# A change to a kernel

A Trainium2 kernel in Tile for eight cores. Each change is traced through the code before it is run; then its result is given, and at the end why.

## The inputs

From the reference program:

~~~python
D_MODEL = 1024
BATCH = 1
SEQ = 256
DEPTH = 2
MEM_LEN = 256
HEAD_DIM = D_MODEL // 16
H_NA = 6
H_DIL = 6
H_MEM = 4
W_NA = H_NA * HEAD_DIM
W_DIL = H_DIL * HEAD_DIM
W_MEM = H_MEM * HEAD_DIM
MIX_WIDTH = W_NA + W_DIL + W_MEM
IN_WIDTH = 3 * W_NA + 3 * W_DIL + W_MEM
GRID_W = 64
NA_KH = 8
NA_KW = 16
NA_QROWS = 2
RPB_H = 2 * NA_KH - 1
RPB_W = 2 * NA_KW - 1
DIL_CFG = ((128, 1), (512, 4), (2048, 16))
DIL_QBLOCK = 128
ROPE_THETA = 10000.0
D_FF = 2816
N_EXPERTS = 8
TOP_K = 2
D_FF_EXPERT = 3584
MOE_BLOCK = 256
N_DENSE = (DEPTH + 1) // 2
N_MOE = DEPTH // 2
RMS_EPS = 1e-6
NEG_INF = -1e30
kernel_name = "hybrid_na_dilated_mem_moe_encoder"
_drawn_inputs = setup_float32
def setup_float32(seed: int = 0) -> dict:
    key = jax.random.key(0)
    ks = jax.random.split(key, 24)
    f32 = jnp.float32
    def nrm(k, shape, scale):
        return jax.random.normal(k, shape, f32) * scale
    def gain(k, shape):
        return 1.0 + 0.05 * jax.random.normal(k, shape, f32)
    return {
        "x": nrm(ks[0], (BATCH, SEQ, D_MODEL), 1.0),
        "mem": nrm(ks[1], (BATCH, MEM_LEN, D_MODEL), 1.0),
        "g_attn": gain(ks[2], (DEPTH, D_MODEL)),
        "w_in": nrm(ks[3], (DEPTH, D_MODEL, IN_WIDTH), D_MODEL ** -0.5),
        "g_qk_na": gain(ks[4], (DEPTH, 2, HEAD_DIM)),
        "rpb_na": nrm(ks[5], (DEPTH, H_NA, RPB_H, RPB_W), 0.1),
        "g_qk_dil": gain(ks[6], (DEPTH, 2, HEAD_DIM)),
        "g_mem": gain(ks[7], (DEPTH, D_MODEL)),
        "w_mem_kv": nrm(ks[8], (DEPTH, D_MODEL, 2 * W_MEM), D_MODEL ** -0.5),
        "g_qk_mem": gain(ks[9], (DEPTH, 2, HEAD_DIM)),
        "g_out": gain(ks[10], (DEPTH, MIX_WIDTH)),
        "w_out": nrm(ks[11], (DEPTH, MIX_WIDTH, D_MODEL), MIX_WIDTH ** -0.5),
        "g_ffn": gain(ks[12], (DEPTH, D_MODEL)),
        "w_gate_dense": nrm(ks[13], (N_DENSE, D_MODEL, D_FF), D_MODEL ** -0.5),
        "w_up_dense": nrm(ks[14], (N_DENSE, D_MODEL, D_FF), D_MODEL ** -0.5),
        "w_down_dense": nrm(ks[15], (N_DENSE, D_FF, D_MODEL), D_FF ** -0.5),
        "w_router": nrm(ks[16], (N_MOE, D_MODEL, N_EXPERTS), D_MODEL ** -0.5),
        "w_gate_moe": nrm(ks[17], (N_MOE, N_EXPERTS, D_MODEL, D_FF_EXPERT), D_MODEL ** -0.5),
        "w_up_moe": nrm(ks[18], (N_MOE, N_EXPERTS, D_MODEL, D_FF_EXPERT), D_MODEL ** -0.5),
        "w_down_moe": nrm(ks[19], (N_MOE, N_EXPERTS, D_FF_EXPERT, D_MODEL), D_FF_EXPERT ** -0.5),
    }
def setup_float32(seed=0):
    import zlib
    import numpy as np
    out = dict(_drawn_inputs(seed))
    spreads = {}
    factors = {}
    for name, (base, spread) in spreads.items():
        noise = np.random.default_rng([zlib.crc32(name.encode()), seed]).standard_normal(out[name].shape)
        drawn = base * np.exp(spread * noise) if base else spread * noise
        out[name] = __import__('jax').numpy.asarray(drawn.astype(out[name].dtype))
    for name, factor in factors.items():
        out[name] = (out[name] * factor).astype(out[name].dtype)
    return out
def setup_inputs():
    return {k: jnp.asarray(v).astype(jnp.bfloat16) for k, v in setup_float32(0).items()}
~~~

## The kernel

This version passes the check below. Parts that the changes do not touch are left out, as marked.

~~~python
import numpy as np
import ml_dtypes
import concourse.bass as bass
from concourse import mybir
A = mybir.AluOpType
AF = mybir.ActivationFunctionType
AX = mybir.AxisListType
BF = mybir.dt.bfloat16
F32 = mybir.dt.float32
I32 = mybir.dt.int32
U32 = mybir.dt.uint32
ALL = ("core_a", "core_b", "hbm")
EPS = 1e-6
def input_shard_spec():
    return {
        "w_out": (None, None, ALL),
        "w_gate_dense": (None, None, ALL),
        "w_up_dense": (None, None, ALL),
        "w_down_dense": (None, ALL, None),
        "w_router": (None, ALL, None),
        "w_gate_moe": (None, None, None, ALL),
        "w_up_moe": (None, None, None, ALL),
        "w_down_moe": (None, None, ALL, None),
    }
def _tables():
    bf = ml_dtypes.bfloat16
    p = np.arange(128)
    ident = np.eye(128)
# ... lines 29 to 39 left out
    rope = np.zeros((3, 128, 512), np.float32)
# ... lines 41 to 44 left out
    NEG = -1e30
# ... lines 46 to 65 left out
    flg = np.zeros((8, 128, 4), np.float32)
# ... lines 67 to 70 left out
def kernel(tc, ins, outs):
    nc = tc.nc
    pe, act, dve, pool, sp = nc.tensor, nc.scalar, nc.vector, nc.gpsimd, nc.sync
# ... lines 74 to 79 left out
    pid = nc.partition_id()
    slot = (pid * 11) // 64
    typ = (pid * 11) // 32
    qoff = pid * 128 + typ * 768
    koff = nc.s_assert_within(qoff - slot * 1152 + 384, 384, 2048)
    moff = nc.s_assert_within((pid - typ * 3) * 128 * slot, 0, 128)
# ... lines 86 to 91 left out
    cur = {}
    def ps():
        return cur["pp"].tile([128, 512], F32, name="ps")
    def ct(shape, dt, name):
        return cp.tile(shape, dt, name=name)
    hist = []
    SYNC = mybir.DependencyInfo(mybir.DependencyClass.Sync, mybir.DependencyReason.DATA)
    def stream(out, in_, depth=2, cond=None):
        r = sp.dma_start(out=out, in_=in_) if cond is None else sp.dma_start(out=out, in_=in_, cond=cond)
        r = getattr(r, "ins", r)
        if depth and len(hist) >= depth:
            tc.add_manual_dep(r, hist[-depth].name, SYNC, reason="bounded number of weight loads in flight")
        hist.append(r)
    NOSYNC = mybir.DependencyInfo(mybir.DependencyClass.NoSync, mybir.DependencyReason.DATA)
    def table(name, after=None):
        r = act.preload_act_table_set(name)
        if after is not None:
            tc.add_manual_dep(getattr(r, "ins", r), getattr(after, "ins", after).name, NOSYNC, reason="table switch point")
        return r
    wgu, wd, wh = {}, {}, {}
    def alloc_w(e, pl, off=None):
        kw = lambda o: {} if off is None else {"offset": off + o}
        wgu[e] = pl.tile([128, 8, 896], BF, name=f"wgu{e}", **kw(0))
        wd[e] = pl.tile([128, 3, 1024], BF, name=f"wd{e}", **kw(14336))
    def load_w(e):
        g = ins["w_gate_moe"][0, e].rearrange("(k p) f -> p k f", p=128)
        u = ins["w_up_moe"][0, e].rearrange("(k p) f -> p k f", p=128)
        a = 448 * (e % 2)
        stream(wgu[e][:, :, a:a + 448], g)
        stream(wgu[e][:, :, 448 - a:896 - a], u)
        b = 64 * (1 - e % 2)
        stream(wd[e][:], ins["w_down_moe"][0, e, b:b + 384].rearrange("(k p) d -> p k d", p=128))
        if e % 2 == 0:
            stream(wh[e][64:128], ins["w_down_moe"][0, e, 0:64], depth=3)
            stream(wh[e][0:64], ins["w_down_moe"][0, e + 1, 384:448], depth=3)
    cst = ct([128, 640], BF, "cst")
    ident, flip, tri, blk, swp = (cst[:, i * 128:(i + 1) * 128] for i in range(5))
    identf = ct([128, 128], F32, "identf")
    onesf = ct([128, 128], F32, "onesf")
    onesb = ct([128, 128], BF, "onesb")
    epsb = ct([128, 128], BF, "epsb")
    bufA_ = ct([128, 8, 130], F32, "bufA")
    bufB_ = ct([128, 8, 130], F32, "bufB")
    KV1_ = ct([128, 2, 8, 130], F32, "KV1")
    bufA, bufB, KV1 = (b[:].bitcast(BF) for b in (bufA_, bufB_, KV1_))
    bufC = bufA[:, :, 0:256]
    KV1r = KV1.rearrange("p s k f -> p (s k f)").rearrange("p (r f) -> p r f", r=8)[:, :, 0:512]
    e6s = ct([128, 8, 18], F32, "e6s")
    xall = ct([128, 8, 768], BF, "xall")
    h3 = ct([128, 2, 128], F32, "h3")
    hT3 = ct([128, 256], F32, "hT3")
    wrg = ct([128, 8], F32, "wrg")
    gown = ct([128, 8], F32, "gown")
    epst = ct([128, 1], F32, "epst")
    eps1 = ct([128, 1], F32, "eps1")
    def rsqrt(o, i, scale):
        act.activation(o, i, AF.Ln, bias=eps1[:, 0:1], scale=scale)
        return act.activation(o, o, AF.Exp, scale=-0.5)
    for e in (0, 2, 4):
        wh[e] = wh[e + 1] = wp.tile([128, 1024], BF, name=f"wh{e}")
# ... lines 152 to 154 left out
    OA, OB, OC = 0, 22656, 22656 + 23552
    ov = lambda shape, dt, name, off: ovp.tile(shape, dt, name=name, offset=off)
    gfr = ct([128, 128], BF, "gfr")
    warm = ct([128, 512], BF, "warm")
    def warmup(n):
        w = ps()
        for _ in range(n):
            pe.matmul(w[:], lhsT=warm[:, 0:128], rhs=warm[:], start=True, stop=True)
    with tc.collective(replica_groups=[list(range(8))],
                       shared_outs=[bufA_[:], bufB_[:], KV1_[:], e6s[:], xall[:, :, 0:512]], sems=9) as cc:
        sems = list(cc.sems)
        def gather(i, dst, src):
            cc.remote_dma_broadcast_einops(dst, src, remote_sem=sems[i], repeat="R p f -> S p R f")
            cc.wait_inc(sems[i], 16, acquire=[dst])
        def alltoall(i, dst, src):
            cc.remote_dma_broadcast_einops(dst, src, remote_sem=sems[i], rearrange="R p S f -> S p R f")
            cc.wait_inc(sems[i], 16, acquire=[dst])
        with tc.sbuf_pool(name="early", bufs=1) as ep, tc.tile_pool(name="psum", bufs=8, space=bass.MemoryType.PSUM) as cur["pp"]:
            def et(shape, dt, name):
                return ep.tile(shape, dt, name=name)
            dve.memset(warm[:], 0.0)
            dve.memset(epst[:], 64 * EPS * EPS)
            dve.memset(eps1[:], EPS)
            warmup(8)
            table("natural_log_exp_and_others")
            xn = ov([128, 2, 2, 1024], BF, "xn", OA)
            KV0 = ov([128, 2, 8, 260], BF, "KV0", OA + 8192)
            WS = [ov([128, 8, 3, 128], BF, "WS0", OA + 16512), ov([128, 8, 3, 128], BF, "WS1", OC)]
            Wgu = ov([128, 8, 2, 352], BF, "Wgu", OB)
            Wdd = ov([128, 3, 1024], BF, "Wdd", OB + 11264)
            Wo = [ov([128, 8, 128], BF, "Wo0", OB + 17408), ov([128, 8, 128], BF, "Wo1", OC + 6144)]
            msgC = ov([128, 8, 2, 128], BF, "msgC", OB + 19456)
            bias = ov([128, 2, 2, 256], BF, "bias", OC + 8192)
            rp = ov([128, 2, 2, 2, 256], BF, "rp", OC + 10240)
            B2 = ov([128, 2, 2, 2, 256], BF, "B2", OC + 14336)
            ra = [ov([128, 2, 2, 256], BF, f"ra{l}", OC + 18432 + 2048 * l) for l in range(2)]
            act.dma_start(out=cst[:], in_=cst_d[:, :])
            for t in range(2):
                (act if t else sp).dma_start(out=xn[:, 0, t], in_=x[0, t * 128:(t + 1) * 128, :])
            grow = et([64, 128], BF, "grow")
            for i, n in enumerate(("g_attn", "g_mem", "g_ffn", "g_out")):
                act.dma_start(out=grow[16 * i:16 * i + 16], in_=ins[n].rearrange("l (k p) -> (l k) p", p=128))
            pool.memset(xn[:, 1], 0.0)
            wi = ins["w_in"].rearrange("l (k p) c -> l p k c", p=128)
            wm = ins["w_mem_kv"].rearrange("l (k p) c -> l p k c", p=128)
            def load_attn(l, depth):
                if l == 0:
                    stream(xn[:, 1], mem[0].rearrange("(t p) d -> p t d", p=128), depth, cond=pid >= 6)
                stream(WS[l][:, :, 0, :], wi[l, :, :, bass.ds(qoff, 128)], depth)
                for i in range(2):
                    stream(WS[l][:, :, 1 + i, :], wm[l, :, :, bass.ds(moff + 256 * i, 128)], depth, cond=pid >= 6)
                    stream(WS[l][:, :, 1 + i, :], wi[l, :, :, bass.ds(koff + 384 * i, 128)], depth, cond=pid < 6)
            load_attn(0, 0)
            grq = et([12, 128], BF, "grq")
            for i, n in enumerate(("g_qk_na", "g_qk_dil", "g_qk_mem")):
                pool.dma_start(out=grq[4 * i:4 * i + 4, 0:64], in_=ins[n].rearrange("l i d -> (l i) d"))
                pool.dma_start(out=grq[4 * i:4 * i + 4, 64:128], in_=ins[n].rearrange("l i d -> (l i) d"))
            sel = et([12, 4], BF, "sel")
            pool.dma_start(out=sel[:], in_=sel_d[bass.ds(typ, 1), :, :].rearrange("a p f -> (a p) f"))
            flg = et([128, 4], F32, "flg")
            pool.dma_start(out=flg[:], in_=flg_d[bass.ds(pid, 1), :, :].rearrange("a p f -> (a p) f"))
            rope = et([128, 512], BF, "rope")
# ... lines 217 to 219 left out
            hoff = nc.s_assert_within(pid - typ * 3, 0, 2) * 930
            def load_rpb(l):
                for r in range(4):
                    for hh in range(2):
                        base = rpv[bass.ds(hoff + (l * 2790 + hh * 465 + (7 - r) * 31 + 15 - 63), 1)]
                        src = bass.AP(tensor=base.tensor, offset=base.offset, ap=[[1, 64], [31, 4], [1, 64]])
                        pool.dma_start(out=rp[(r % 2) * 64:(r % 2) * 64 + 64, l, r // 2, hh, :].rearrange("p (a b) -> p a b", a=4), in_=src)
# ... lines 227 to 246 left out
            SS = [et([128, 2, 2], F32, f"SS{l}") for l in range(2)]
            gT = et([128, 64], F32, "gT")
            def transposes(s):
                pts = []
                for k4 in range(0, 8, 4):
                    pt = ps()
                    ptb = pt[:].bitcast(BF).rearrange("p (k t c) -> p k t c", k=4, t=2)
                    for k in range(4):
                        for t in range(2):
                            pe.transpose(ptb[:, k, t, :], xn[:, s, t, (k4 + k) * 128:(k4 + k + 1) * 128], ident)
                    pts.append(pt)
                return pts
            def evac(pts, s, l):
                dst = (KV0, KV1)[l]
                for k in range(8):
                    src = pts[k // 4][:].bitcast(BF)[:, (k % 4) * 256:(k % 4 + 1) * 256]
                    c = 16 * s + l * 8 + k
                    if k % 2:
                        act.activation(dst[:, s, k, 0:256], src, AF.Copy, scale=gT[:, c:c + 1])
                    else:
                        dve.tensor_scalar(dst[:, s, k, 0:256], src, gT[:, c:c + 1], None, A.mult)
# ... lines 268 to 281 left out
            pool.tensor_copy(xresf[:], xres[:])
            for s_ in range(2):
                for t in range(2):
                    act.activation(sq[:], xn[:, s_, t, :], AF.Square, accum_out=SS[0][:, s_, t:t + 1])
            def rope_tables(l):
                for i in range(2):
                    dve.tensor_scalar(ra[l][:, :, i, :], rope[:].rearrange("p (a t) -> p a t", a=2), gqk[:, l * 2 + i:l * 2 + i + 1], None, A.mult)
            def bias_tables(l):
                for hh in range(2):
                    dve.scalar_tensor_tensor(B2[:, l, :, hh, :], rp[:, l, :, hh, :], flg[:, 1:2], bias[:, 1], A.mult, A.add)
            rope_tables(0)
            vz = et([128, 2, 384], BF, "vz")
            pool.memset(vz[:], 0.0)
            def transposed_msg(h, msg, gcol):
                st = msg[:, 256:260].bitcast(F32)
                scr = et([128, 2, 128], BF, "scr_msg")
                pt = ps()
                for t in range(2):
                    pe.transpose(pt[:, t * 128:(t + 1) * 128], h[:, t, :], identf[:])
                    act.activation(scr[:, t], h[:, t, :], AF.Square, accum_out=st[:, t:t + 1])
                dve.tensor_scalar(msg[:, 0:256], pt[:, 0:256], gcol, None, A.mult)
                return pt
            def stats_sum(buf, n):
                return buf[:, :, 256:260].bitcast(F32).rearrange("p r t -> p t r")
            def attention(l, KV, eidx):
                Ssel = et([128, 2], F32, f"Ssel{l}")
# ... lines 308 to 310 left out
                for i in range(2):
                    pj = ps()
                    for k in range(8):
                        rhs = KV[:, 0, k, 0:256] if i == 0 else KV[:, bass.ds(slot, 1), k, 0:256].rearrange("p a f -> p (a f)")
                        pe.matmul(pj[:, 0:256], lhsT=WS[l][:, k, i, :], rhs=rhs, start=(k == 0), stop=(k == 7))
                    pps.append(pj)
                qks = []
                t1 = et([128, 2, 256], BF, "t1")
# ... lines 319 to 325 left out
                for i in range(2):
# ... lines 327 to 336 left out
                    pe.matmul(pr2[:, 0:256], lhsT=swp, rhs=t2[:, i], start=False, stop=True)
                    act.activation(Rq[:, i], pr[:, 256:512], AF.Ln, bias=epst[:, 0:1])
                    act.activation(Rq[:, i], Rq[:, i], AF.Exp, scale=-0.5)
                    dve.tensor_tensor(qk[:, i * 256:(i + 1) * 256], pr2[:, 0:256], Rq[:, i], A.mult)
                bias_tables(l)
                pv = ps()
                rv = et([128, 2], F32, "rv")
                rsqrt(rv[:], Ssel[:], 1 / 1024)
                for t in range(2):
                    for k in range(8):
                        pe.matmul(pv[:, t * 128:(t + 1) * 128], lhsT=KV[:, bass.ds(slot, 1), k, t * 128:(t + 1) * 128].rearrange("p a f -> p (a f)"), rhs=WS[l][:, k, 2, :], start=(k == 0), stop=(k == 7))
                for t in range(2):
                    act.activation(vz[:, t].rearrange("p (h s) -> p h s", s=192)[:, :, 0:64], pv[:, t * 128:(t + 1) * 128].rearrange("p (h s) -> p h s", h=2), AF.Copy, scale=rv[:, t:t + 1])
                psc = [ps() for _ in range(2)]
                for hh in range(2):
                    for t in range(2):
# ... lines 353 to 355 left out
                for t in range(2):
                    for hh in range(2):
                        o = psc[hh][:, t * 256:(t + 1) * 256]
                        hs = slice(hh * 64, hh * 64 + 64)
                        pe.matmul(o, lhsT=qk[hs, t * 128:(t + 1) * 128], rhs=qk[hs, 256:512], start=False, stop=(t == 1))
                PT = et([128, 2, 2, 2, 128], BF, "PT")
                for hh in range(2):
                    mx = et([128, 2], F32, f"mx{hh}")
                    ls = et([128, 2], F32, f"ls{hh}")
                    P = et([128, 2, 256], BF, f"P{hh}")
                    dve.tensor_reduce(mx[:], psc[hh][:].rearrange("p (t k) -> p t k", t=2), AX.X, A.max, negate=True)
# ... lines 367 to 386 left out
                act.activation(sqo[:], po[:, 0:256], AF.Square)
                pst = ps()
                for t in range(2):
                    pe.matmul(pst[:, t:t + 1], lhsT=sqo[:, t * 128:(t + 1) * 128], rhs=onesb[:, 0:1], start=True, stop=True)
                dve.tensor_scalar(msg[:, 256:260].bitcast(F32), pst[:, 0:2], flg[:, 0:1], None, A.mult)
                gather(eidx, bufA_[:], msg_[:])
                if l == 0:
                    dve.tensor_scalar(wrg[:], wr[:], gown[:, 2:3], None, A.mult)
                    dve.tensor_copy(SS[1][:, 1], SS[0][:, 1])
                    evac(transposes(1), 1, 1)
                    load_rpb(1)
                    rope_tables(1)
                warmup(8)
                st = bufA[:, :, 256:260].bitcast(F32)
                gs = et([128, 2, 3], F32, "gs")
                dve.tensor_reduce(gs[:, :, 0:2], st[:, 0:6].rearrange("p (g r) t -> p t g r", r=3), AX.X, A.add)
                dve.tensor_tensor(gs[:, :, 2], st[:, 6, :], st[:, 7, :], A.add)
                rsqrt(gs[:].rearrange("p t g -> p (t g)"), gs[:].rearrange("p t g -> p (t g)"), 1.0)
# ... lines 405 to 415 left out
            alloc_w(3, ovp, OA)
            load_w(3)
            msgB_ = et([128, 130], F32, "msgB")
            msgB = msgB_[:].bitcast(BF)
            transposed_msg(h1, msgB, gown[:, 0:1])
            gather(1, bufB_[:], msgB_[:])
            warmup(10)
            sB = et([128, 2], F32, "sB")
            dve.tensor_reduce(sB[:], stats_sum(bufB, 8), AX.X, A.add)
            table("silu_and_others", after=rsqrt(sB[:], sB[:], 1 / 1024))
            dgf = et([128, 2, 128], F32, "dgf")
            prb = ps()
# ... lines 428 to 430 left out
                pe.matmul(prb[:, t * 128:(t + 1) * 128], lhsT=onesf[:], rhs=dgf[:, t], start=True, stop=True)
            RB = et([128, 256], F32, "RB")
            dve.tensor_copy(RB[:], prb[:, 0:256])
            aT = et([128, 3, 256], BF, "aT")
            for m in range(3):
                n = 128 if m < 2 else 96
                pgu = ps()
                for i in range(2):
                    for k in range(8):
                        pe.matmul(pgu[0:n, i * 256:(i + 1) * 256], lhsT=Wgu[:, k, i, m * 128:m * 128 + n], rhs=bufB[:, k, 0:256], start=(k == 0), stop=(k == 7))
                gg = et([128, 256], F32, f"gg")
                dve.tensor_tensor(gg[0:n], pgu[0:n, 0:256], RB[0:n], A.mult)
                sg = et([128, 256], BF, f"sg{m}")
                last = act.activation(sg[0:n], gg[0:n], AF.Silu)
# ... lines 445 to 469 left out
            warmup(10)
            dve.tensor_reduce(SS[1][:, 0], stats_sum(KV1[:, 0], 8), AX.X, A.add)
            attention(1, KV1, 4)
            alloc_w(5, ovp, OC)
            load_w(5)
            mE = ct([128, 2, 9], F32, "mE")
            pt = ps()
            scr = et([128, 2, 128], BF, "scr_msg")
            for t in range(2):
                pe.transpose(pt[:, t * 128:(t + 1) * 128], h3[:, t, :], identf[:])
                act.activation(scr[:, t], h3[:, t, :], AF.Square, accum_out=mE[:, t, 8:9])
            dve.tensor_copy(hT3[:], pt[:, 0:256])
            pl = ps()
            for t in range(2):
                pe.matmul(pl[:, t * 8:(t + 1) * 8], lhsT=hT3[:, t * 128:(t + 1) * 128], rhs=wrg[:], start=True, stop=True)
            dve.tensor_copy(mE[:, :, 0:8], pl[:, 0:16].rearrange("p (t e) -> p t e", t=2))
            gather(5, e6s[:], mE[:].rearrange("p t j -> p (t j)"))
        with tc.sbuf_pool(name="moe", bufs=1) as mp, tc.tile_pool(name="psg", bufs=1, space=bass.MemoryType.PSUM) as pg4, tc.tile_pool(name="psm", bufs=4, space=bass.MemoryType.PSUM) as cur["pp"]:
            pgs = [pg4.tile([128, 512], F32, name=f"pgu{i}") for i in range(4)]
            for p_ in pgs:
                dve.memset(p_[:], 0.0)
            def mt(shape, dt, name):
                return mp.tile(shape, dt, name=name)
            L = mt([128, 2, 9], F32, "L")
            dve.tensor_reduce(L[:].rearrange("p t j -> p (t j)"), e6s[:].rearrange("p r j -> p j r"), AX.X, A.add)
            rr = mt([128, 2], F32, "rr")
            rsqrt(rr[:], L[:, :, 8], 1 / 1024)
            io8 = mt([128, 8], F32, "io8")
            pool.iota(io8[:], pattern=[[1, 8]], base=0, channel_multiplier=0, allow_small_or_imprecise_dtypes=True)
            io512 = mt([128, 512], F32, "io512")
            pool.iota(io512[:], pattern=[[1, 512]], base=0, channel_multiplier=0, allow_small_or_imprecise_dtypes=True)
            m8 = mt([128, 2, 8], F32, "m8")
            i8 = mt([128, 2, 8], U32, "i8")
            idx = mt([128, 2, 2], F32, "idx")
            M = mt([128, 2, 2, 8], BF, "M")
            MS = mt([128, 2, 8], BF, "MS")
            XS = mt([128, 2, 8], BF, "XS")
            X1 = mt([128, 2, 8], BF, "X1")
            for t in range(2):
                dve.max(m8[:, t], L[:, t, 0:8])
                dve.max_index(i8[:, t], m8[:, t], L[:, t, 0:8])
            dve.tensor_copy(idx[:], i8[:, :, 0:2])
            for t in range(2):
                for j in range(2):
                    dve.tensor_scalar(M[:, t, j], io8[:], idx[:, t, j:j + 1], None, A.is_equal)
                dve.tensor_tensor(MS[:, t], M[:, t, 0], M[:, t, 1], A.add)
                dve.tensor_scalar(X1[:, t], io8[:], idx[:, t, 0:1], None, A.is_gt)
                dve.scalar_tensor_tensor(XS[:, t], io8[:], idx[:, t, 1:2], X1[:, t], A.is_gt, A.add)
            pp1 = ps()
            for t in range(2):
                o = pp1[:, t * 8:(t + 1) * 8]
# ... lines 521 to 540 left out
            S = mt([128, 2, 2, 512], BF, "S")
            for t in range(2):
                for j in range(2):
                    dve.tensor_scalar(S[:, t, j], io512[:], pos[:, t, j:j + 1], None, A.is_equal)
            un = mt([128, 2, 128], BF, "un")
            for t in range(2):
                dve.scalar_tensor_tensor(un[:, t], h3[:, t], rr[:, t:t + 1], gfr[:], A.mult, A.mult)
            px = ps()
            for n, (t, j) in enumerate(((0, 0), (0, 1), (1, 0), (1, 1))):
                pe.matmul(px[:], lhsT=un[:, t], rhs=S[:, t, j], start=(n == 0), stop=(n == 3))
            mX = mt([128, 512], BF, "mX")
            dve.tensor_copy(mX[:], px[:])
            gather(6, xall[:, :, 0:512], mX[:])
            warmup(12)
            pool.memset(xall[:, :, 512:768], 0.0)
            ge = mt([128, 2], F32, "ge")
            g2 = mt([128, 2], F32, "g2")
# ... lines 558 to 564 left out
            SG = mt([128, 2, 512], BF, "SG")
            SGT = mt([128, 2, 4, 128], BF, "SGT")
            def scatter_matrix():
                for t in range(2):
                    dve.tensor_scalar(SG[:, t], S[:, t, 0], g1[:, t:t + 1], None, A.mult)
                    dve.scalar_tensor_tensor(SG[:, t], S[:, t, 1], g2[:, t:t + 1], SG[:, t], A.mult, A.add)
                    pt = ps()
                    for s in range(4):
                        pe.transpose(pt[:].bitcast(BF)[:, s * 128:(s + 1) * 128], SG[:, t, s * 128:(s + 1) * 128], ident)
                    dve.tensor_copy(SGT[:, t].rearrange("p s q -> p (s q)"), pt[:].bitcast(BF)[:, 0:512])
            WHY = "a count of tokens per expert, 256 at most and 512 in all"
            starts = {}
            B = lambda v, lo, hi: nc.s_assert_within(v, lo, hi, skip_runtime_bounds_check_because=WHY)
# ... lines 578 to 599 left out
            SR = lambda eng, a, e: a.shape_from_register(eng.shape_register(e))
            xes = [mt([128, 8, 256], BF, f"xe{i}") for i in range(2)]
            def fetch(e):
                dve.tensor_copy(xes[e % 2][:], xall[:, :, bass.ds(starts[dve, e], 256)])
            def gate_up(e):
                xe, ae = (xes[e % 2] if e else xall[:, :, 0:256]), aes[e % 2]
                H = (slice(0, 64), slice(64, 128))
                where = {}
                for b, pair in enumerate(((0, 3), (1, 4), (2, 5), (6,))):
                    for i, j in enumerate(pair):
                        where[j] = pgs[b][:, i * 256:(i + 1) * 256]
                        for k in range(8):
                            pe.matmul(SR(pe, where[j], e), lhsT=wgu[e][:, k, j * 128:(j + 1) * 128], rhs=SR(pe, xe[:, k, :], e), start=(k == 0), stop=(k == 7))
                even = e % 2 == 0
                for m in range(4):
                    sg = sgs[m % 2]
                    if even:
                        ups, chunks = where[m + 3], ((0,) if m == 0 else (2 * m - 1, 2 * m))
                        gat = lambda c: (where[c // 2], c % 2)
                        part = slice(64, 128) if m == 0 else slice(0, 128)
                    else:
                        ups, chunks = where[m], ((6,) if m == 3 else (2 * m, 2 * m + 1))
                        gat = lambda c: (where[(c + 7) // 2], (c + 1) % 2)
                        part = slice(0, 64) if m == 3 else slice(0, 128)
                    for c in chunks:
                        t_, h_ = gat(c)
                        act.activation(SR(act, sg[H[1 - h_]], e), SR(act, t_[H[h_]], e), AF.Silu)
                    dve.tensor_tensor(ae[part, m], sg[part], ups[part], A.mult)
            def down(e):
                ae = aes[e % 2]
                for d in range(8):
                    if d % 2 == 0:
                        pd = ps()
                    for m in range(4):
                        pe.matmul(SR(pe, pd[:, (d % 2) * 256:(d % 2 + 1) * 256], e), lhsT=(wh[e][:] if m == 3 * (e % 2) else wd[e][:, m - 1 + e % 2])[:, d * 128:(d + 1) * 128], rhs=SR(pe, ae[:, m, :], e), start=(m == 0), stop=(m == 3))
                    if d % 2:
                        eng = act if d % 4 == 1 else dve
                        a, b = (SR(eng, v, 8 + e) for v in (ye[:, d - 1:d + 1], pd[:].rearrange("p (d n) -> p d n", d=2)))
                        if eng is act:
                            act.activation(a, b, AF.Copy)
                        else:
                            dve.tensor_copy(a, b)
                eng = dve if e == 7 else pool
                eng.tensor_copy(yall[:, :, bass.ds(starts[eng, e], 256)], ye)
            fetch(1)
            for e in range(9):
                if e < 8:
                    if e >= 6:
                        wgu[e], wd[e], wh[e] = wgu[e - 6], wd[e - 6], wh[0]
                        load_w(e)
                    gate_up(e)
                    if e + 2 < 8:
                        fetch(e + 2)
                if e == 0:
                    scatter_matrix()
                if e >= 1:
                    down(e - 1)
            alltoall(7, KV1r, yall[:, :, 0:512])
            warmup(16)
            pys = ps()
            for s in range(4):
                for r in range(8):
                    pe.matmul(pys[:, s * 128:(s + 1) * 128], lhsT=KV1r[:, r, s * 128:(s + 1) * 128], rhs=ident, start=(r == 0), stop=(r == 7))
            ys = mt([128, 4, 128], BF, "ys")
            dve.tensor_copy(ys[:].rearrange("p s f -> p (s f)"), pys[:])
            pf = ps()
            for t in range(2):
                for s in range(4):
                    pe.matmul(pf[:, t * 128:(t + 1) * 128], lhsT=SGT[:, t, s, :], rhs=ys[:, s, :], start=(s == 0), stop=(s == 3))
            mF = mt([128, 256], BF, "mF")
            dve.tensor_tensor(mF[:], pf[:, 0:256], h3[:].rearrange("p t f -> p (t f)"), A.add)
            gather(8, bufC, mF[:])
            for t in range(2):
                (sp if t == 0 else act).dma_start(out=out[0, t * 128:(t + 1) * 128, :].rearrange("p (r c) -> p r c", r=8), in_=bufC[:, :, t * 128:(t + 1) * 128])
    es.close()
~~~

## The check

Each version is built for the chip and then run in the instruction-level simulator with its race detector on. The run must end, and the outputs must be finite and agree with the reference within bounds. A version can fail by a data race, a semaphore race, a deadlock, NaN or inf, wrong values, a read of memory that it has not written, or a refusal by the build. The simulator fills memory that was never written with NaN and refuses most reads of bytes that still belong to an earlier tile. Tile gives a tile its slot at its first write; tiles of one tag take their slots in the order in which the code first writes them, while other ready work may be reordered; a deadlock over slots is found when the kernel is built. The race detector takes semaphore waits and drains, with what follows from them, as order. Queue order serves between TensorE's matmuls and transposes, except in the row-tile case below; on another engine it does not order a compute instruction's write after an earlier compute instruction's read, whatever the distance. It also counts as data races, when nothing orders them, two engines on one PSUM bank and 32-partition quadrant, reads included; two matmuls from different row tiles of one tiling mode into one bank and quadrant; and two Pool instructions in which different Q7 cores both read or both write the same 16 partitions, the cores being counted from each operand's start partition. A wait on an engine's compute instruction covers its earlier compute instructions. Most reads of SBUF or PSUM bytes last written under another tensor's name are refused, padding included.

## Change 1, to the kernel above

~~~diff
--- before.py
+++ after.py
@@ -96,13 +96,18 @@
         return cp.tile(shape, dt, name=name)
     hist = []
     SYNC = mybir.DependencyInfo(mybir.DependencyClass.Sync, mybir.DependencyReason.DATA)
-    def stream(out, in_, depth=2, cond=None):
+    def stream(out, in_, depth=2, cond=None, gate=None):
         r = sp.dma_start(out=out, in_=in_) if cond is None else sp.dma_start(out=out, in_=in_, cond=cond)
         r = getattr(r, "ins", r)
         if depth and len(hist) >= depth:
             tc.add_manual_dep(r, hist[-depth].name, SYNC, reason="bounded number of weight loads in flight")
+        if gate is not None:
+            tc.add_manual_dep(r, getattr(gate, "ins", gate).name, SYNC, reason="load held back behind an exchange")
         hist.append(r)
+        return r
     NOSYNC = mybir.DependencyInfo(mybir.DependencyClass.NoSync, mybir.DependencyReason.DATA)
+    def pin(inst, after):
+        tc.add_manual_dep(getattr(inst, "ins", inst), getattr(after, "ins", after).name, NOSYNC, reason="issue order")
     def table(name, after=None):
         r = act.preload_act_table_set(name)
         if after is not None:
@@ -113,17 +118,21 @@
         kw = lambda o: {} if off is None else {"offset": off + o}
         wgu[e] = pl.tile([128, 8, 896], BF, name=f"wgu{e}", **kw(0))
         wd[e] = pl.tile([128, 3, 1024], BF, name=f"wd{e}", **kw(14336))
-    def load_w(e):
+    def load_gu(e, gate=None):
         g = ins["w_gate_moe"][0, e].rearrange("(k p) f -> p k f", p=128)
         u = ins["w_up_moe"][0, e].rearrange("(k p) f -> p k f", p=128)
         a = 448 * (e % 2)
-        stream(wgu[e][:, :, a:a + 448], g)
+        stream(wgu[e][:, :, a:a + 448], g, gate=gate)
         stream(wgu[e][:, :, 448 - a:896 - a], u)
+    def load_d(e):
         b = 64 * (1 - e % 2)
         stream(wd[e][:], ins["w_down_moe"][0, e, b:b + 384].rearrange("(k p) d -> p k d", p=128))
         if e % 2 == 0:
             stream(wh[e][64:128], ins["w_down_moe"][0, e, 0:64], depth=3)
             stream(wh[e][0:64], ins["w_down_moe"][0, e + 1, 384:448], depth=3)
+    def load_w(e, gate=None):
+        load_gu(e, gate)
+        load_d(e)
     cst = ct([128, 640], BF, "cst")
     ident, flip, tri, blk, swp = (cst[:, i * 128:(i + 1) * 128] for i in range(5))
     identf = ct([128, 128], F32, "identf")
@@ -157,7 +166,7 @@
     gfr = ct([128, 128], BF, "gfr")
     warm = ct([128, 512], BF, "warm")
     def warmup(n):
-        w = ps()
+        w = cur["warm"]
         for _ in range(n):
             pe.matmul(w[:], lhsT=warm[:, 0:128], rhs=warm[:], start=True, stop=True)
     with tc.collective(replica_groups=[list(range(8))],
@@ -169,14 +178,14 @@
         def alltoall(i, dst, src):
             cc.remote_dma_broadcast_einops(dst, src, remote_sem=sems[i], rearrange="R p S f -> S p R f")
             cc.wait_inc(sems[i], 16, acquire=[dst])
-        with tc.sbuf_pool(name="early", bufs=1) as ep, tc.tile_pool(name="psum", bufs=8, space=bass.MemoryType.PSUM) as cur["pp"]:
+        with tc.sbuf_pool(name="early", bufs=1) as ep, tc.tile_pool(name="psum", bufs=7, space=bass.MemoryType.PSUM) as cur["pp"], tc.tile_pool(name="psw", bufs=1, space=bass.MemoryType.PSUM) as pwp:
+            cur["warm"] = pwp.tile([128, 512], F32, name="warmps")
             def et(shape, dt, name):
                 return ep.tile(shape, dt, name=name)
             dve.memset(warm[:], 0.0)
             dve.memset(epst[:], 64 * EPS * EPS)
             dve.memset(eps1[:], EPS)
             warmup(8)
-            table("natural_log_exp_and_others")
             xn = ov([128, 2, 2, 1024], BF, "xn", OA)
             KV0 = ov([128, 2, 8, 260], BF, "KV0", OA + 8192)
             WS = [ov([128, 8, 3, 128], BF, "WS0", OA + 16512), ov([128, 8, 3, 128], BF, "WS1", OC)]
@@ -190,25 +199,30 @@
             ra = [ov([128, 2, 2, 256], BF, f"ra{l}", OC + 18432 + 2048 * l) for l in range(2)]
             act.dma_start(out=cst[:], in_=cst_d[:, :])
             for t in range(2):
-                (act if t else sp).dma_start(out=xn[:, 0, t], in_=x[0, t * 128:(t + 1) * 128, :])
+                act.dma_start(out=xn[:, 0, t], in_=x[0, t * 128:(t + 1) * 128, :])
+            table("natural_log_exp_and_others")
             grow = et([64, 128], BF, "grow")
             for i, n in enumerate(("g_attn", "g_mem", "g_ffn", "g_out")):
-                act.dma_start(out=grow[16 * i:16 * i + 16], in_=ins[n].rearrange("l (k p) -> (l k) p", p=128))
-            pool.memset(xn[:, 1], 0.0)
+                pool.dma_start(out=grow[16 * i:16 * i + 16], in_=ins[n].rearrange("l (k p) -> (l k) p", p=128))
+            dve.memset(xn[:, 1].rearrange("p t d -> p (t d)").bitcast(F32), 0.0)
             wi = ins["w_in"].rearrange("l (k p) c -> l p k c", p=128)
             wm = ins["w_mem_kv"].rearrange("l (k p) c -> l p k c", p=128)
+            memw = {}
+            def after_mem(inst, l, i):
+                tc.add_manual_dep(getattr(inst, "ins", inst), memw[l][i].name, SYNC, reason="either of the two loads")
             def load_attn(l, depth):
+                stream(WS[l][:, :, 0, :], wi[l, :, :, bass.ds(qoff, 128)], depth)
                 if l == 0:
                     stream(xn[:, 1], mem[0].rearrange("(t p) d -> p t d", p=128), depth, cond=pid >= 6)
-                stream(WS[l][:, :, 0, :], wi[l, :, :, bass.ds(qoff, 128)], depth)
+                a = [stream(WS[l][:, :, 1 + i, :], wm[l, :, :, bass.ds(moff + 256 * i, 128)], depth, cond=pid >= 6) for i in range(2)]
+                b = [stream(WS[l][:, :, 1 + i, :], wi[l, :, :, bass.ds(koff + 384 * i, 128)], 0, cond=pid < 6) for i in range(2)]
                 for i in range(2):
-                    stream(WS[l][:, :, 1 + i, :], wm[l, :, :, bass.ds(moff + 256 * i, 128)], depth, cond=pid >= 6)
-                    stream(WS[l][:, :, 1 + i, :], wi[l, :, :, bass.ds(koff + 384 * i, 128)], depth, cond=pid < 6)
+                    tc.declare_no_dep(b[i], a[i], reason="the two conditions exclude each other")
+                memw[l] = a
             load_attn(0, 0)
             grq = et([12, 128], BF, "grq")
             for i, n in enumerate(("g_qk_na", "g_qk_dil", "g_qk_mem")):
-                pool.dma_start(out=grq[4 * i:4 * i + 4, 0:64], in_=ins[n].rearrange("l i d -> (l i) d"))
-                pool.dma_start(out=grq[4 * i:4 * i + 4, 64:128], in_=ins[n].rearrange("l i d -> (l i) d"))
+                pool.dma_start(out=grq[4 * i:4 * i + 4].rearrange("p (a d) -> p a d", a=2), in_=ins[n].rearrange("l i d -> (l i) d").unsqueeze(1).broadcast_to([4, 2, 64]))
             sel = et([12, 4], BF, "sel")
             pool.dma_start(out=sel[:], in_=sel_d[bass.ds(typ, 1), :, :].rearrange("a p f -> (a p) f"))
             flg = et([128, 4], F32, "flg")
@@ -283,12 +297,16 @@
             for s_ in range(2):
                 for t in range(2):
                     act.activation(sq[:], xn[:, s_, t, :], AF.Square, accum_out=SS[0][:, s_, t:t + 1])
-            def rope_tables(l):
+            def rope_tables(l, after=None):
                 for i in range(2):
-                    dve.tensor_scalar(ra[l][:, :, i, :], rope[:].rearrange("p (a t) -> p a t", a=2), gqk[:, l * 2 + i:l * 2 + i + 1], None, A.mult)
-            def bias_tables(l):
+                    r = dve.tensor_scalar(ra[l][:, :, i, :], rope[:].rearrange("p (a t) -> p a t", a=2), gqk[:, l * 2 + i:l * 2 + i + 1], None, A.mult)
+                    if after is not None:
+                        pin(r, after)
+            def bias_tables(l, after=None):
                 for hh in range(2):
-                    dve.scalar_tensor_tensor(B2[:, l, :, hh, :], rp[:, l, :, hh, :], flg[:, 1:2], bias[:, 1], A.mult, A.add)
+                    r = dve.scalar_tensor_tensor(B2[:, l, :, hh, :], rp[:, l, :, hh, :], flg[:, 1:2], bias[:, 1], A.mult, A.add)
+                    if after is not None:
+                        pin(r, after)
             rope_tables(0)
             vz = et([128, 2, 384], BF, "vz")
             pool.memset(vz[:], 0.0)
@@ -299,8 +317,7 @@
                 for t in range(2):
                     pe.transpose(pt[:, t * 128:(t + 1) * 128], h[:, t, :], identf[:])
                     act.activation(scr[:, t], h[:, t, :], AF.Square, accum_out=st[:, t:t + 1])
-                dve.tensor_scalar(msg[:, 0:256], pt[:, 0:256], gcol, None, A.mult)
-                return pt
+                return dve.tensor_scalar(msg[:, 0:256], pt[:, 0:256], gcol, None, A.mult)
             def stats_sum(buf, n):
                 return buf[:, :, 256:260].bitcast(F32).rearrange("p r t -> p t r")
             def attention(l, KV, eidx):
@@ -312,7 +329,9 @@
                     pj = ps()
                     for k in range(8):
                         rhs = KV[:, 0, k, 0:256] if i == 0 else KV[:, bass.ds(slot, 1), k, 0:256].rearrange("p a f -> p (a f)")
-                        pe.matmul(pj[:, 0:256], lhsT=WS[l][:, k, i, :], rhs=rhs, start=(k == 0), stop=(k == 7))
+                        mm = pe.matmul(pj[:, 0:256], lhsT=WS[l][:, k, i, :], rhs=rhs, start=(k == 0), stop=(k == 7))
+                        if i == 1:
+                            after_mem(mm, l, 0)
                     pps.append(pj)
                 qks = []
                 t1 = et([128, 2, 256], BF, "t1")
@@ -338,13 +357,15 @@
                     act.activation(Rq[:, i], pr[:, 256:512], AF.Ln, bias=epst[:, 0:1])
                     act.activation(Rq[:, i], Rq[:, i], AF.Exp, scale=-0.5)
                     dve.tensor_tensor(qk[:, i * 256:(i + 1) * 256], pr2[:, 0:256], Rq[:, i], A.mult)
-                bias_tables(l)
+                if l == 0:
+                    bias_tables(0)
                 pv = ps()
                 rv = et([128, 2], F32, "rv")
                 rsqrt(rv[:], Ssel[:], 1 / 1024)
                 for t in range(2):
                     for k in range(8):
-                        pe.matmul(pv[:, t * 128:(t + 1) * 128], lhsT=KV[:, bass.ds(slot, 1), k, t * 128:(t + 1) * 128].rearrange("p a f -> p (a f)"), rhs=WS[l][:, k, 2, :], start=(k == 0), stop=(k == 7))
+                        mm = pe.matmul(pv[:, t * 128:(t + 1) * 128], lhsT=KV[:, bass.ds(slot, 1), k, t * 128:(t + 1) * 128].rearrange("p a f -> p (a f)"), rhs=WS[l][:, k, 2, :], start=(k == 0), stop=(k == 7))
+                        after_mem(mm, l, 1)
                 for t in range(2):
                     act.activation(vz[:, t].rearrange("p (h s) -> p h s", s=192)[:, :, 0:64], pv[:, t * 128:(t + 1) * 128].rearrange("p (h s) -> p h s", h=2), AF.Copy, scale=rv[:, t:t + 1])
                 psc = [ps() for _ in range(2)]
@@ -358,6 +379,7 @@
                         o = psc[hh][:, t * 256:(t + 1) * 256]
                         hs = slice(hh * 64, hh * 64 + 64)
                         pe.matmul(o, lhsT=qk[hs, t * 128:(t + 1) * 128], rhs=qk[hs, 256:512], start=False, stop=(t == 1))
+                warmup(6)
                 PT = et([128, 2, 2, 2, 128], BF, "PT")
                 for hh in range(2):
                     mx = et([128, 2], F32, f"mx{hh}")
@@ -388,15 +410,15 @@
                 pst = ps()
                 for t in range(2):
                     pe.matmul(pst[:, t:t + 1], lhsT=sqo[:, t * 128:(t + 1) * 128], rhs=onesb[:, 0:1], start=True, stop=True)
-                dve.tensor_scalar(msg[:, 256:260].bitcast(F32), pst[:, 0:2], flg[:, 0:1], None, A.mult)
+                lastmsg = dve.tensor_scalar(msg[:, 256:260].bitcast(F32), pst[:, 0:2], flg[:, 0:1], None, A.mult)
                 gather(eidx, bufA_[:], msg_[:])
                 if l == 0:
                     dve.tensor_scalar(wrg[:], wr[:], gown[:, 2:3], None, A.mult)
                     dve.tensor_copy(SS[1][:, 1], SS[0][:, 1])
                     evac(transposes(1), 1, 1)
                     load_rpb(1)
-                    rope_tables(1)
-                warmup(8)
+                    rope_tables(1, lastmsg)
+                warmup(6)
                 st = bufA[:, :, 256:260].bitcast(F32)
                 gs = et([128, 2, 3], F32, "gs")
                 dve.tensor_reduce(gs[:, :, 0:2], st[:, 0:6].rearrange("p (g r) t -> p t g r", r=3), AX.X, A.add)
@@ -417,9 +439,19 @@
             load_w(3)
             msgB_ = et([128, 130], F32, "msgB")
             msgB = msgB_[:].bitcast(BF)
-            transposed_msg(h1, msgB, gown[:, 0:1])
+            lastB = transposed_msg(h1, msgB, gown[:, 0:1])
             gather(1, bufB_[:], msgB_[:])
-            warmup(10)
+            bias_tables(1, lastB)
+            warmup(12)
+            aT = et([128, 3, 256], BF, "aT")
+            def dense_gu(m):
+                n = 128 if m < 2 else 96
+                pgu = ps()
+                for i in range(2):
+                    for k in range(8):
+                        pe.matmul(pgu[0:n, i * 256:(i + 1) * 256], lhsT=Wgu[:, k, i, m * 128:m * 128 + n], rhs=bufB[:, k, 0:256], start=(k == 0), stop=(k == 7))
+                return n, pgu
+            first = dense_gu(0)
             sB = et([128, 2], F32, "sB")
             dve.tensor_reduce(sB[:], stats_sum(bufB, 8), AX.X, A.add)
             table("silu_and_others", after=rsqrt(sB[:], sB[:], 1 / 1024))
@@ -431,13 +463,8 @@
                 pe.matmul(prb[:, t * 128:(t + 1) * 128], lhsT=onesf[:], rhs=dgf[:, t], start=True, stop=True)
             RB = et([128, 256], F32, "RB")
             dve.tensor_copy(RB[:], prb[:, 0:256])
-            aT = et([128, 3, 256], BF, "aT")
             for m in range(3):
-                n = 128 if m < 2 else 96
-                pgu = ps()
-                for i in range(2):
-                    for k in range(8):
-                        pe.matmul(pgu[0:n, i * 256:(i + 1) * 256], lhsT=Wgu[:, k, i, m * 128:m * 128 + n], rhs=bufB[:, k, 0:256], start=(k == 0), stop=(k == 7))
+                n, pgu = first if m == 0 else dense_gu(m)
                 gg = et([128, 256], F32, f"gg")
                 dve.tensor_tensor(gg[0:n], pgu[0:n, 0:256], RB[0:n], A.mult)
                 sg = et([128, 256], BF, f"sg{m}")
@@ -471,7 +498,6 @@
             dve.tensor_reduce(SS[1][:, 0], stats_sum(KV1[:, 0], 8), AX.X, A.add)
             attention(1, KV1, 4)
             alloc_w(5, ovp, OC)
-            load_w(5)
             mE = ct([128, 2, 9], F32, "mE")
             pt = ps()
             scr = et([128, 2, 128], BF, "scr_msg")
@@ -482,21 +508,29 @@
             pl = ps()
             for t in range(2):
                 pe.matmul(pl[:, t * 8:(t + 1) * 8], lhsT=hT3[:, t * 128:(t + 1) * 128], rhs=wrg[:], start=True, stop=True)
-            dve.tensor_copy(mE[:, :, 0:8], pl[:, 0:16].rearrange("p (t e) -> p t e", t=2))
+            lastE = dve.tensor_copy(mE[:, :, 0:8], pl[:, 0:16].rearrange("p (t e) -> p t e", t=2))
+            load_w(5, lastE)
             gather(5, e6s[:], mE[:].rearrange("p t j -> p (t j)"))
         with tc.sbuf_pool(name="moe", bufs=1) as mp, tc.tile_pool(name="psg", bufs=1, space=bass.MemoryType.PSUM) as pg4, tc.tile_pool(name="psm", bufs=4, space=bass.MemoryType.PSUM) as cur["pp"]:
             pgs = [pg4.tile([128, 512], F32, name=f"pgu{i}") for i in range(4)]
             for p_ in pgs:
                 dve.memset(p_[:], 0.0)
+            cur["warm"] = pgs[3]
             def mt(shape, dt, name):
                 return mp.tile(shape, dt, name=name)
+            hg = mt([128, 2, 128], F32, "hg")
+            for t in range(2):
+                pool.tensor_tensor(hg[:, t], h3[:, t], gfr[:], A.mult)
             L = mt([128, 2, 9], F32, "L")
             dve.tensor_reduce(L[:].rearrange("p t j -> p (t j)"), e6s[:].rearrange("p r j -> p j r"), AX.X, A.add)
             rr = mt([128, 2], F32, "rr")
             rsqrt(rr[:], L[:, :, 8], 1 / 1024)
+            un = mt([128, 2, 128], BF, "un")
+            for t in range(2):
+                act.activation(un[:, t], hg[:, t], AF.Copy, scale=rr[:, t:t + 1])
             io8 = mt([128, 8], F32, "io8")
             pool.iota(io8[:], pattern=[[1, 8]], base=0, channel_multiplier=0, allow_small_or_imprecise_dtypes=True)
-            io512 = mt([128, 512], F32, "io512")
+            io512 = mt([128, 512], mybir.dt.int16, "io512")
             pool.iota(io512[:], pattern=[[1, 512]], base=0, channel_multiplier=0, allow_small_or_imprecise_dtypes=True)
             m8 = mt([128, 2, 8], F32, "m8")
             i8 = mt([128, 2, 8], U32, "i8")
@@ -504,17 +538,17 @@
             M = mt([128, 2, 2, 8], BF, "M")
             MS = mt([128, 2, 8], BF, "MS")
             XS = mt([128, 2, 8], BF, "XS")
-            X1 = mt([128, 2, 8], BF, "X1")
+            X2 = mt([128, 2, 2, 8], BF, "X2")
             for t in range(2):
                 dve.max(m8[:, t], L[:, t, 0:8])
                 dve.max_index(i8[:, t], m8[:, t], L[:, t, 0:8])
             dve.tensor_copy(idx[:], i8[:, :, 0:2])
-            for t in range(2):
-                for j in range(2):
-                    dve.tensor_scalar(M[:, t, j], io8[:], idx[:, t, j:j + 1], None, A.is_equal)
-                dve.tensor_tensor(MS[:, t], M[:, t, 0], M[:, t, 1], A.add)
-                dve.tensor_scalar(X1[:, t], io8[:], idx[:, t, 0:1], None, A.is_gt)
-                dve.scalar_tensor_tensor(XS[:, t], io8[:], idx[:, t, 1:2], X1[:, t], A.is_gt, A.add)
+            io4 = io8[:].unsqueeze(1).unsqueeze(1).broadcast_to([128, 2, 2, 8])
+            ix4 = idx[:].unsqueeze(3).broadcast_to([128, 2, 2, 8])
+            dve.tensor_tensor(M[:], io4, ix4, A.is_equal)
+            dve.tensor_tensor(X2[:], io4, ix4, A.is_gt)
+            dve.tensor_tensor(MS[:], M[:, :, 0], M[:, :, 1], A.add)
+            dve.tensor_tensor(XS[:], X2[:, :, 0], X2[:, :, 1], A.add)
             pp1 = ps()
             for t in range(2):
                 o = pp1[:, t * 8:(t + 1) * 8]
@@ -542,14 +576,12 @@
             for t in range(2):
                 for j in range(2):
                     dve.tensor_scalar(S[:, t, j], io512[:], pos[:, t, j:j + 1], None, A.is_equal)
-            un = mt([128, 2, 128], BF, "un")
-            for t in range(2):
-                dve.scalar_tensor_tensor(un[:, t], h3[:, t], rr[:, t:t + 1], gfr[:], A.mult, A.mult)
             px = ps()
             for n, (t, j) in enumerate(((0, 0), (0, 1), (1, 0), (1, 1))):
                 pe.matmul(px[:], lhsT=un[:, t], rhs=S[:, t, j], start=(n == 0), stop=(n == 3))
             mX = mt([128, 512], BF, "mX")
-            dve.tensor_copy(mX[:], px[:])
+            dve.tensor_copy(mX[:, 0:288], px[:, 0:288])
+            act.activation(mX[:, 288:512], px[:, 288:512], AF.Copy)
             gather(6, xall[:, :, 0:512], mX[:])
             warmup(12)
             pool.memset(xall[:, :, 512:768], 0.0)
@@ -644,31 +676,38 @@
             fetch(1)
             for e in range(9):
                 if e < 8:
-                    if e >= 6:
-                        wgu[e], wd[e], wh[e] = wgu[e - 6], wd[e - 6], wh[0]
-                        load_w(e)
                     gate_up(e)
                     if e + 2 < 8:
                         fetch(e + 2)
-                if e == 0:
+                if e == 1:
                     scatter_matrix()
                 if e >= 1:
                     down(e - 1)
+                if e == 2:
+                    for n in (6, 7):
+                        wgu[n], wd[n], wh[n] = wgu[n - 6], wd[n - 6], wh[0]
+                    load_gu(6)
+                    load_gu(7)
+                    load_d(6)
+                    load_d(7)
             alltoall(7, KV1r, yall[:, :, 0:512])
             warmup(16)
-            pys = ps()
-            for s in range(4):
+            ys = mt([128, 4, 128], BF, "ys")
+            pfs = [ps() for _ in range(2)]
+            for s_ in range(4):
+                pys = pgs[s_ % 2]
                 for r in range(8):
-                    pe.matmul(pys[:, s * 128:(s + 1) * 128], lhsT=KV1r[:, r, s * 128:(s + 1) * 128], rhs=ident, start=(r == 0), stop=(r == 7))
-            ys = mt([128, 4, 128], BF, "ys")
-            dve.tensor_copy(ys[:].rearrange("p s f -> p (s f)"), pys[:])
-            pf = ps()
-            for t in range(2):
-                for s in range(4):
-                    pe.matmul(pf[:, t * 128:(t + 1) * 128], lhsT=SGT[:, t, s, :], rhs=ys[:, s, :], start=(s == 0), stop=(s == 3))
+                    pe.matmul(pys[:, 0:128], lhsT=KV1r[:, r, s_ * 128:(s_ + 1) * 128], rhs=ident, start=(r == 0), stop=(r == 7))
+                dve.tensor_copy(ys[:, s_], pys[:, 0:128])
+            for s_ in range(4):
+                for t in range(2):
+                    pe.matmul(pfs[t][:, 0:128], lhsT=SGT[:, t, s_, :], rhs=ys[:, s_, :], start=(s_ == 0), stop=(s_ == 3))
             mF = mt([128, 256], BF, "mF")
-            dve.tensor_tensor(mF[:], pf[:, 0:256], h3[:].rearrange("p t f -> p (t f)"), A.add)
-            gather(8, bufC, mF[:])
-            for t in range(2):
-                (sp if t == 0 else act).dma_start(out=out[0, t * 128:(t + 1) * 128, :].rearrange("p (r c) -> p r c", r=8), in_=bufC[:, :, t * 128:(t + 1) * 128])
+            for t in range(2):
+                dve.tensor_tensor(mF[:, t * 128:(t + 1) * 128], pfs[t][:, 0:128], h3[:, t], A.add)
+            bufO = bufA_[:].rearrange("p r f -> p (r f)").bitcast(BF)[:, 0:2048].rearrange("p (t r f) -> p t r f", t=2, r=8)
+            cc.remote_dma_broadcast_einops(bufO, mF[:].rearrange("p (t f) -> p t f", t=2), remote_sem=sems[8], repeat="R p t f -> S p t R f")
+            cc.wait_inc(sems[8], 16, acquire=[bufA_[:]])
+            for t in range(2):
+                (sp if t == 0 else act).dma_start(out=out[0, t * 128:(t + 1) * 128, :], in_=bufO[:, t].rearrange("p r f -> p (r f)"))
     es.close()
~~~

### Trace

**Step 1. Hunks in order.**
- `stream` gains `gate` and returns the instruction; `pin` adds a NoSync edge.
- `load_w` splits into `load_gu` and `load_d`.
- `warmup` writes `cur["warm"]`: early, a bank `warmps` (tag `ps` drops from 8 slots to 7); later, `pgs[3]`.
- Start-up: `x` and the table load on ACT, `grow` on Pool, `xn[:, 1]` zeroed by DVE through an F32 view.
- `load_attn`: conditional loads `a`, `b` into `WS[l]` declared independent; `after_mem` ties matmuls to `a`. `grq` becomes three broadcast DMAs.
- `rope_tables(1)` pinned; `bias_tables(1)` moved ahead of attention 1; `transposed_msg` returns its DVE write.
- `dense_gu(0)` moved ahead of `sB`; `load_w(5)` moved behind `lastE`.
- MoE: `hg`, `un` on ACT, `io512` int16, batched `M`, `X2`, `MS`, `XS`; `mX` copied by DVE and ACT.
- Loads 6 and 7 at e == 2, scatter at e == 1; tail through `pgs[0..1]`, `pfs`, `bufO`.

**Step 2. The two conditional loads.** Does a matmul read a half-landed `WS`? For i = 0, `a[0]` writes `WS[l][:, :, 1, :]` when `pid >= 6` and `b[0]` the same bytes when `pid < 6`. One of the two moves data on any core, so no pair of writes meets. With the edge gone, the tracker may name only `b[i]` as last writer, and on cores 6 and 7 that one is skipped. The K projection reads column 1 and carries `after_mem(mm, l, 0)`; the V projection reads column 2 and carries `after_mem(mm, l, 1)`; each sits inside its `k` loop, so all 8 and all 16 matmuls have it. The Q projection reads column 0, an ordinary load. The edge is Sync, so it waits for the DMA. The call that fills `memw[1]` is in a part left out, as is whatever else lines 308-310 do.

**Step 3. `hist`.** `b` uses depth 0, so it gets no `hist` edge to an earlier load. Every edge points to an earlier instruction, so there is no cycle. `gate` is `lastE`, traced before `load_w(5, lastE)`; `lastE` needs `pl`, `hT3` and `h3`, none of which needs expert 5.

**Step 4. Overlay at OC.** `wgu5` and `wd5` cover OC to OC + 20480. WS1, Wo1, bias, rp, B2 and ra lie there, and all are last used in attention 1, before the first write of `wgu5`. `bias_tables(1, lastB)` writes `B2[:, 1]` earlier than before. Its inputs are `rp[:, 1]` (from `load_rpb(1)` in the `l == 0` branch, traced earlier), `flg` and `bias`. Both pins tie DVE work to earlier DVE work. No writer is missing.

**Step 5. PSUM in the early part.** 7 + 1 = 8 banks. Could seven slots deadlock? The printed sequence in attention is two `pj`, `pr`/`pr2` tiles, `pv`, two `psc`, `po`, `pst`; each `pj` is consumed before the scores, and `psc` is followed by few tiles before its readers. In the dense part first writes go pgu(0), `prb`, pgu(1), pgu(2): pgu(0) stays live across `prb`, whose reader is the `RB` copy, so few are held at once. Warm-ups formerly took slots too and no longer do. Some allocations in attention are left out. `warmps` has no reader and only TensorE writes it, with full-array matmuls.

**Step 6. `pgs[3]` as warm bank.** `gate_up` reads columns beyond a shape register, so do warm-ups disturb them? `warm` is `memset` to 0.0, so 12 matmuls with `start=True` write zeros over the zeros. For e = 0 `where[6]` follows on the same queue. The final `warmup(16)` follows `gate_up(7)`, whose ACT and DVE reads of that tile Tile orders, and nothing reads `pgs[3]` afterwards.

**Step 7. Start-up moves.** `xn[:, 1]` is 2 × 1024 bf16 in a row, 1024 F32 words, the same tensor; the conditional `mem` load is traced after it. `grq` destination is [4, 2, 64] and the source [4, 1, 64] broadcast to the same; a source may repeat, by the Trainium skill's page on DMA.

**Step 8. Router arithmetic.** `io4` has steps 0, 0, 1 and `ix4` steps 2, 1, 0 over [2, 2, 8]: three free dims, which fits the three-pattern form. `M[t, j, e]` is io8[e] == idx[t, j]; `XS` sums two `is_gt` results, as before. `io512` holds 0..511, which int16 holds exactly, and DVE converts it to fp32 before comparing with `pos`. `un` becomes (h3·g)·r instead of (h3·r)·g, a rounding difference. `hg` is a Pool op on SBUF, all operands from partition 0, so each core keeps to its own 16 partitions. Space: `hg` adds 1024 bytes, `io512` gives 1024 back, `X2` adds 32.

**Step 9. `mX` split.** DVE reads `px[:, 0:288]` and ACT `px[:, 288:512]`: one bank, two engines, which the PSUM page of the Trainium skill counts as a collision even for two reads. No line in the kernel orders them. However, `px` is one tile, and Tile's bank-level tracking serializes any same-bank pair of two engines within a tensor, so ACT waits for DVE. The columns cover 0 to 511 and `gather(6)` reads both writes.

**Step 10. Loads 6 and 7.** Trip e = 2 runs `gate_up(2)`, `fetch(4)`, `down(1)`, then the loads. `wgu[0]` was last read in `gate_up(0)`, `wgu[1]` in `gate_up(1)`, `wd[0]` in `down(0)`, `wd[1]` and `wh[0]` in `down(1)`. All are traced earlier, so Tile sees each write after those reads. `load_d(6)` fills `wh[0][64:128]` from expert 6 and `[0:64]` from expert 7, which `down(6)` and `down(7)` read as slots 6 and 7. `gate_up(6)` at e = 6 finds its names set. Scatter at e = 1 needs `S`, `g1`, `g2`; `SGT` is read only in the tail.

**Step 11. Tail compute.** s_ = 0, 1, 2, 3 use banks pgs[0], [1], [0], [1]; trip 2 overwrites after the DVE copy of trip 0, tracked on the tile. The two `pfs` are separate tiles, hence separate banks, so interleaved accumulation groups do not clear each other's bits. `pfs` takes 2 of 4 slots.

**Step 12. Final exchange.** `bufA_` flattens to 1040 F32, 2080 bf16, of which 2048 = 2·8·128. Sender R fills `[t, R, f]`; output row t·128 + p then reads `(r f)` = 1024 columns in core order, correct. All eight senders cover all 2048 elements. The wait is 16 on `sems[8]`, the same count as the other exchanges despite their different shapes, and `acquire=[bufA_[:]]` covers `bufO` under the same tensor. Could a peer overwrite `bufA` while another core still reads exchange 4? A peer sends 8 only after exchange 7 arrived from every core, and each core's exchange 7 follows, by data, its h3 and so its reads of `bufA`.

**Step 13. Weighing.** No fault is established. Remaining doubts are seven slots through the unseen part of attention, and any unseen caller that used the tile formerly returned by `transposed_msg`. The riskiest new access is the K and V matmuls reading `WS` after `declare_no_dep`; `after_mem(mm, l, 0)` and `after_mem(mm, l, 1)` close it. The shared `px` bank is closed by Tile's per-tensor bank order. The forecast is that the version passes.

Verdict before the run: it passes the check (chance of passing: 82 in 100).

### Result

The version passed the check.

## Why change 1 passed

A near version failed with a data race:

~~~text
concourse.bass_interp.WorkerRaceCondition: Worker process crashed during simulation: 7 (exit code 1), 8 (exit code 1)
Worker 7 raised bass_rust.RaceCondition: Single-core race (core 6)
READ(WS0_241) without proper synchronization with prior op WRITE(WS0_241) that updates DMAHW5_88 to 16, but this READ only waited on DMAHW5_88 >= 0. The prior op is SDMA packets on HWDGE queue of SP (qSPDynamicHW) engines 0,1,2,3,4,5,6,7,8,9,10,11,12,13,14,15 (#2 on engine 0).
[cut]
~~~

From that version to this one:

~~~diff
--- before.py
+++ after.py
@@ -208,4 +208,7 @@
             wi = ins["w_in"].rearrange("l (k p) c -> l p k c", p=128)
             wm = ins["w_mem_kv"].rearrange("l (k p) c -> l p k c", p=128)
+            memw = {}
+            def after_mem(inst, l, i):
+                tc.add_manual_dep(getattr(inst, "ins", inst), memw[l][i].name, SYNC, reason="either of the two loads")
             def load_attn(l, depth):
                 stream(WS[l][:, :, 0, :], wi[l, :, :, bass.ds(qoff, 128)], depth)
@@ -216,4 +219,5 @@
                 for i in range(2):
                     tc.declare_no_dep(b[i], a[i], reason="the two conditions exclude each other")
+                memw[l] = a
             load_attn(0, 0)
             grq = et([12, 128], BF, "grq")
@@ -326,5 +330,7 @@
                     for k in range(8):
                         rhs = KV[:, 0, k, 0:256] if i == 0 else KV[:, bass.ds(slot, 1), k, 0:256].rearrange("p a f -> p (a f)")
-                        pe.matmul(pj[:, 0:256], lhsT=WS[l][:, k, i, :], rhs=rhs, start=(k == 0), stop=(k == 7))
+                        mm = pe.matmul(pj[:, 0:256], lhsT=WS[l][:, k, i, :], rhs=rhs, start=(k == 0), stop=(k == 7))
+                        if i == 1:
+                            after_mem(mm, l, 0)
                     pps.append(pj)
                 qks = []
@@ -359,5 +365,6 @@
                 for t in range(2):
                     for k in range(8):
-                        pe.matmul(pv[:, t * 128:(t + 1) * 128], lhsT=KV[:, bass.ds(slot, 1), k, t * 128:(t + 1) * 128].rearrange("p a f -> p (a f)"), rhs=WS[l][:, k, 2, :], start=(k == 0), stop=(k == 7))
+                        mm = pe.matmul(pv[:, t * 128:(t + 1) * 128], lhsT=KV[:, bass.ds(slot, 1), k, t * 128:(t + 1) * 128].rearrange("p a f -> p (a f)"), rhs=WS[l][:, k, 2, :], start=(k == 0), stop=(k == 7))
+                        after_mem(mm, l, 1)
                 for t in range(2):
                     act.activation(vz[:, t].rearrange("p (h s) -> p h s", s=192)[:, :, 0:64], pv[:, t * 128:(t + 1) * 128].rearrange("p (h s) -> p h s", h=2), AF.Copy, scale=rv[:, t:t + 1])
~~~

The easiest place to break is the pair of conditional loads in `load_attn`. `a[i]` (`cond=pid >= 6`) and `b[i]` (`cond=pid < 6`) write the same columns of `WS[l]`, and `tc.declare_no_dep(b[i], a[i], ...)` removes the order between them. Likely the projections then depended only on the later-traced `b[i]`, which moves no data on core 6. The version holds because `after_mem` gives each K and V matmul a SYNC edge to `memw[l][i]`, that is `a[i]`.

The near version lacks just those lines. Its message is from core 6, where `pid >= 6` holds: a READ of `WS0_241` "only waited on DMAHW5_88 >= 0", while the prior write on SP's queue brings that semaphore to 16. The write is likely `a[0]` and the reader a K projection matmul; the message names neither.

The rule is in the DMA page, and the message fits it: of the counts on the load's semaphore only the full 16 shows that its data landed. That the tracker dropped the edge to `a[i]` is inferred from the two runs.

Before the change no `declare_no_dep` stood there; likely the order of the second write after the first carried the wait. On a chip (not run) the near version could read weights that have not landed.

The trace in hindsight. Step 2 decided it: it saw that the tracker may name only `b[i]`, skipped on cores 6 and 7, and closed that with `after_mem` on 8 K and 16 V matmuls; both counts are right.

Step 4 is false in its account of `ra` and of the last uses. It places `ra` in OC to OC + 20480, but `ra[1]` starts at OC + 18432 + 2048 = OC + 20480, past the end. "all are last used in attention 1" fails for `rp`, whose last printed use is `bias_tables(1, lastB)`, before that call, and for `ra[0]`, which is read in attention 0 alone. Step 6 is false in one detail: in `gate_up(7)` only ACT reads `pgs[3]`, because for an odd expert DVE's `ups` are `where[0]` to `where[3]`, which lie in the other three banks. None of this harms the result.

Steps 2, 5, 12 and 13 lean on left-out lines: the `load_attn` call for layer 1, the tiles inside attention, and the writing of `h3`. The pass settles the seven `ps` slots and any use of `transposed_msg`'s result.

To carry over. When two loads under exclusive conditions write the same bytes and the dependency between them is declared away, check that every reader depends on both, since a reader that waits for only one of them waits, on some cores, for a load that is skipped.
